# A change to a kernel

A Trainium2 kernel in Tile. Each change is traced through the code before it is run; then its result is given, and at the end why.

## The inputs

From the reference program:

~~~python
D_MODEL = 1024
BATCH = 1
SEQ = 512
DEPTH = 1
HEAD_DIM = 64
N_HEADS_MOBA = 8
N_HEADS_SB = 8
WIDTH_MOBA = N_HEADS_MOBA * HEAD_DIM
WIDTH_SB = N_HEADS_SB * HEAD_DIM
MOBA_BLOCK = 256
MOBA_TOPK = 3
MOBA_Q_CHUNK = 16
SB_Q_BLOCK = 128
REL_BUCKETS = 32
REL_MAX_DIST = 128
NORM_EPS = 1e-6
NEG_INF = -1e30
PROJ_SPLITS = [WIDTH_MOBA] * 4 + [WIDTH_SB] * 4 + [D_MODEL] * 2
IN_WIDTH = sum(PROJ_SPLITS)
SPLIT_POINTS = [int(c) for c in np.cumsum(PROJ_SPLITS)[:-1]]
kernel_name = "hybrid_moba_stickbreaking_block"
_drawn_inputs = setup_inputs
def setup_inputs(seed: int = 0) -> dict:
    key = jax.random.key(seed)
    ks = jax.random.split(key, 10)
    f32 = jnp.float32
    x = jax.random.normal(ks[0], (BATCH, SEQ, D_MODEL), f32)
    norm_w = 1.0 + 0.02 * jax.random.normal(ks[1], (DEPTH, D_MODEL), f32)
    w_in = jax.random.normal(ks[2], (DEPTH, D_MODEL, IN_WIDTH), f32) * D_MODEL ** -0.5
    merge_gate_b = 0.01 * jax.random.normal(ks[3], (DEPTH, 2 * D_MODEL), f32)
    q_norm_w = 1.0 + 0.02 * jax.random.normal(ks[4], (DEPTH, HEAD_DIM), f32)
    k_norm_w = 1.0 + 0.02 * jax.random.normal(ks[5], (DEPTH, HEAD_DIM), f32)
    rel_bias = 0.2 * jax.random.normal(ks[6], (N_HEADS_MOBA, REL_BUCKETS), f32)
    w_up_moba = jax.random.normal(ks[7], (DEPTH, WIDTH_MOBA, D_MODEL), f32) * WIDTH_MOBA ** -0.5
    w_up_sb = jax.random.normal(ks[8], (DEPTH, WIDTH_SB, D_MODEL), f32) * WIDTH_SB ** -0.5
    w_out = jax.random.normal(ks[9], (DEPTH, D_MODEL, D_MODEL), f32) * D_MODEL ** -0.5
    return {"x": x, "norm_w": norm_w, "w_in": w_in, "merge_gate_b": merge_gate_b,
            "q_norm_w": q_norm_w, "k_norm_w": k_norm_w, "rel_bias": rel_bias,
            "w_up_moba": w_up_moba, "w_up_sb": w_up_sb, "w_out": w_out}
def setup_inputs(seed=0):
    import zlib
    import numpy as np
    out = dict(_drawn_inputs(seed))
    spreads = {}
    factors = {'norm_w': 7.659,
     'merge_gate_b': 42.633,
     'q_norm_w': 8.0,
     'k_norm_w': 8.0,
     'rel_bias': 6.823}
    for name, (base, spread) in spreads.items():
        noise = np.random.default_rng([zlib.crc32(name.encode()), seed]).standard_normal(out[name].shape)
        drawn = base * np.exp(spread * noise) if base else spread * noise
        out[name] = __import__('jax').numpy.asarray(drawn.astype(out[name].dtype))
    for name, factor in factors.items():
        out[name] = (out[name] * factor).astype(out[name].dtype)
    return out
~~~

## The kernel

This version passes the check below. Parts that the changes do not touch are left out, as marked.

~~~python
from contextlib import ExitStack, nullcontext
import numpy as np
import concourse.bass as bass
import concourse.tile as tile
from concourse import mybir
from concourse._compat import with_exitstack
F32 = mybir.dt.float32
F32R = mybir.dt.float32r
BF16 = mybir.dt.bfloat16
AF = mybir.ActivationFunctionType
ALU = mybir.AluOpType
AX = mybir.AxisListType
P = 128
S = 512
HS = S // 2
D = 1024
KT = D // P
NT = S // P
H = 8
HD = 64
BUCKETS = 32
MAX_DIST = 128
EPS = 1e-6
BIG = 1e30
TW = S + P
SM = 32
WARM = 9
BLK = [0, 4, 7, 9, 10]
PQ = BLK[-1] * 32
TERMS = {"T1": ("11", "12"), "T2": ("22", "T1"), "T3": ("22", "12"), "T4": ("21", "T2")}
BLOCKS = [b + h for b in ("11", "21", "12", "22") for h in "ab"]
OUT = [b + h for b in ("11", "21", "T2", "T1", "T3", "22", "T4") for h in "ab"]
# ... lines 33 to 47 stand in the diff
    V, A, G, T = nc.vector, nc.scalar, nc.gpsimd, nc.tensor
    PSUM = bass.MemoryType.PSUM
    cp = ctx.enter_context(tc.tile_pool(name="cp", bufs=1))
    wp = ctx.enter_context(tc.tile_pool(name="wp", bufs=3))
    xp = ctx.enter_context(tc.tile_pool(name="xp", bufs=8))
    vp = ctx.enter_context(tc.tile_pool(name="vp", bufs=8))
    gp = ctx.enter_context(tc.tile_pool(name="gp", bufs=30))
    tp = ctx.enter_context(tc.tile_pool(name="tp", bufs=4))
    dp = ctx.enter_context(tc.tile_pool(name="dp", bufs=1, space=bass.MemoryType.DRAM))
    pp = ctx.enter_context(tc.tile_pool(name="pp", bufs=2, space=PSUM))
    BANKS = {"pj": 2, "s": 6}
    def bank(tag, name):
        return pp.tile([P, S], F32, tag=tag, bufs=BANKS[tag], name=name)
    def slot(name, dt=F32):
        return gp.tile([P, S], dt, tag="g", name=name)
    x0 = cp.tile([P, SM + S], F32, name="x0")
    raw0 = wp.tile([P, 1024], F32, tag="wr", bufs=3, name="wr0")
    nc.sync.dma_start(x0[:, :SM + P], xT[:, :SM + P])
    nc.scalar.dma_start(raw0[:, :S], w[0][:, :S])
    warm = tp.tile([P, P], BF16, tag="sx", bufs=2, name="warm")
    V.memset(warm, 0.0)
    half = cp.tile([P, NT], F32, name="half")
    G.memset(half, -0.5)
    spare = cp.tile([P, NT], F32, name="spare")
    A.activation(spare, half, AF.Copy)
    e_dr = dp.tile([H, TW], F32, name="e_dr")
    rb = cp.tile([H, BUCKETS], F32, name="rb")
    sm = x0[:, :SM]
    nw, mb, qw, kw = sm[:, 0:8], sm[:, 8:24], sm[:, 24:25], sm[:, 25:26]
# ... lines 77 to 102 stand in the diff
            for n in range(2):
                for name in names:
                    if n == 0:
                        sums[name] = vp.tile([P, H // 2, 2, P], F32, tag="v", name=name).rearrange("p a b d -> p (a b d)")
                    blk = TERMS[name[:2]][n]
                    src = sums[blk + name[2]] if blk[0] == "T" else w[WO + BLOCKS.index(blk + name[2])]
                    nc.gpsimd.dma_start(sums[name], src, **({"accum_op": ALU.add} if n else {}))
    count = [0]
    def load_w():
        while len(ahead) < 3 and count[0] < len(stream):
            ahead.append(fetch_w(count[0]))
            count[0] += 1
        return ahead.pop(0)
    def fetch_w(c):
        cuts = ((0, 512), (512, 1024)) if c < 2 else ((0, 1024),)
        item = stream[c]
# ... lines 119 to 125 stand in the diff
                    raw_x(2 * c)
                if a or c:
                    nc.sync.dma_start(raw[:, a:b], src[:, a:b])
                if a == 0 and c < 4:
                    for k in (0, 1) if c == 0 else (2 * c + 1,):
                        raw_x(k)
        hi = wp.tile([P, 1024], F32R, tag="wh", name=f"wh{c}")
        lo = wp.tile([P, 1024], F32R, tag="wl", name=f"wl{c}")
        if c == 0:
            low[c] = load_x(0)
        for a, b in cuts:
            A.activation(hi[:, a:b], raw[:, a:b], AF.Copy)
            with tc.issue_after(low[0]) if c == 0 else nullcontext():
                low[c] = V.tensor_tensor(lo[:, a:b], raw[:, a:b], hi[:, a:b].bitcast(F32), op=ALU.subtract).ins
        return hi, lo
    xH, xL = [], []
    xraw = {}
    def raw_x(k):
# ... lines 144 to 146 left out
        else:
            xraw[k] = slot(f"xr{k}")
# ... lines 149 to 151 left out
    def load_x(k):
        raw = xraw[k]
        h = xp.tile([P, S], F32R, tag="xh", name=f"xh{k}")
        l = xp.tile([P, S], F32R, tag="xl", name=f"xl{k}")
        if k == 0:
            for cs in (slice(0, P), slice(P, S)):
                V.tensor_scalar(h[:, cs], raw[:, cs], nw[:, k:k + 1], None, op0=ALU.mult)
        else:
            A.activation(h, raw, AF.Copy, scale=nw[:, k:k + 1])
        last = V.scalar_tensor_tensor(l, raw, nw[:, k:k + 1], h.bitcast(F32), op0=ALU.mult, op1=ALU.subtract)
# ... lines 162 to 165 left out
    for i in range(WARM):
        T.matmul(pw.rearrange("p (i t) -> p i t", t=P), warm, warm.unsqueeze(1).to_broadcast([P, NT, P]),
                 start=True, stop=True)
    GROUPS = (("s", "s", "s", "s"), ("s", "s", "pj", "pj"))
    end, guard = [None], [None]
    def mm3(ps, aH, aL, bH, bL, start, stop, on=False):
        with tc.issue_after(guard[0]) if guard[0] and start else nullcontext():
            T.matmul(ps, aH, bL, start=start, stop=False, skip_group_check=on)
        T.matmul(ps, aL, bH, start=False, stop=False, skip_group_check=on)
        end[0] = T.matmul(ps, aH, bH, start=False, stop=stop, skip_group_check=on).ins
    def section_tc(group, name, first=False, hooks=None):
        ps = [bank(GROUPS[group][t], f"{name}{t}") for t in range(NT)]
        for c in range(4):
            hi, lo = load_w()
            if first:
                for k in (2 * c, 2 * c + 1)[c == 0:]:
                    load_x(k)
            if first and c == 0:
                opening(ps, hi, lo)
            for kk, t in steps(c) if not first or c else ():
                k = 2 * c + kk
                cs = slice(kk * S, (kk + 1) * S)
                ts = slice(t * P, (t + 1) * P)
                mm3(ps[t], xH[k][:, ts], xL[k][:, ts], hi[:, cs], lo[:, cs], k == 0, k == KT - 1)
            if hooks and c in hooks:
                hooks[c]()
        return ps
    def section_k(hooks):
        psr = bank("pj", "psR")
        ps = [bank(GROUPS[1][t], f"ka{t}") for t in range(NT)]
        w_of = [load_w()]
        for c in range(4):
            tiles = ((0, range(3)), (1, range(3)), (0, (3,)), (1, (3,))) if c == 0 else ((c, range(NT)),) if c > 1 else ()
            for n, (cc, ts_of) in enumerate(tiles):
# ... lines 200 to 212 stand in the diff
        for k in range(2):
            for n, (x, y) in enumerate(((xH, hi), (xL, hi), (xH, lo))):
                for t in range(NT):
                    T.matmul(ps[t], x[k][:, t * P:(t + 1) * P], y[:, k * S:(k + 1) * S],
                             start=(k == 0 and n == 0), stop=False)
    def steps(c, n=NT):
        if c == 3:
            return [(kk, i) for i in range(n) for kk in range(2)]
        return [(kk, i) for kk in range(2) for i in range(n)]
    last = {}
    ss = cp.tile([P, 2, NT], F32, name="ss")
    r = cp.tile([P, NT], F32, name="r")
    ms = cp.tile([P, NT], F32, name="ms")
    ones = cp.tile([P, P], F32R, name="ones")
    spare_ones = cp.tile([P, P], F32, name="spare_ones")
    G.memset(spare_ones, 1.0)
    A.activation(ones, spare_ones, AF.Copy)
    def row_norm():
        for t in range(NT):
            for m in range(2):
                xn = slot(f"xn{t}{m}")
                nc.sync.dma_start(xn, x[t * P:(t + 1) * P, m * S:(m + 1) * S])
                A.activation(xn, xn, AF.Square, accum_out=ss[:, m, t:t + 1])
        with tc.issue_after(last["table"]):
            G.tensor_tensor(ms, ss[:, 0, :], ss[:, 1, :], op=ALU.add)
        G.tensor_scalar(ms, ms, 1.0 / D, EPS, op0=ALU.mult, op1=ALU.add)
        G.tensor_tensor(r, ms, half, op=ALU.pow)
    begin = cp.tile([P, S], F32, name="begin")
    G.memset(begin, 0.0)
    G.affine_select(out=begin, in_=begin, pattern=[[-1, S]], compare_op=ALU.not_equal, fill=1.0, base=S - P - 1,
                    channel_multiplier=1)
    oms = [cp.tile([P, n + 1], F32, name=f"om{n}{i}") for i, n in enumerate((P, 2 * P, S, S))]
    for om in oms:
        G.memset(om[:, om.shape[1] - 1:], 1.0)
    e_sb = cp.tile([H, TW], F32, name="e_sb")
    G.memset(e_sb, BIG)
    def bias_table():
        for b, m, n in _t5_runs():
            last["table"] = G.tensor_scalar(e_sb[:, m:m + n], rb[:, b:b + 1].to_broadcast([H, n]), -1.0, 1.0,
# ... lines 252 to 258 stand in the diff
    V.tensor_tensor(rr[1], r, rr[0].bitcast(F32), op=ALU.subtract)
    diag = [slot(f"diag{n}", F32R) for n in range(2)]
    eye = begin[:, S - P - 1:S - 1]
    V.tensor_tensor(diag[0].rearrange("p (t q) -> p t q", t=NT), eye.unsqueeze(1).to_broadcast([P, NT, P]),
                    rr[0].bitcast(F32).unsqueeze(2).to_broadcast([P, NT, P]), op=ALU.mult)
    for t in range(NT):
        A.activation(diag[1][:, t * P:(t + 1) * P], eye, AF.Copy, scale=rr[1][:, t:t + 1])
    def spread_rows(ps):
        T.matmul(ps, ones, diag[1], start=True, stop=False)
        T.matmul(ps, ones, diag[0], start=False, stop=True)
        A.activation(R, ps, AF.Copy)
    def normalize(k):
        raw = xraw[k]
        V.scalar_tensor_tensor(raw, raw, nw[:, k:k + 1], R, op0=ALU.mult, op1=ALU.mult)
        A.activation(xH[k], raw, AF.Copy)
        V.tensor_tensor(xL[k], raw, xH[k].bitcast(F32), op=ALU.subtract)
    mixed = {}
    def mix_x(k):
        a, b = xraw[k], xraw[k + 4]
        left, right = slice(0, HS), slice(HS, S)
        V.tensor_tensor(b[:, right], a[:, right], b[:, right], op=ALU.subtract)
        V.tensor_tensor(a[:, right], a[:, left], a[:, right], op=ALU.subtract)
        V.tensor_tensor(a[:, left], b[:, right], a[:, left], op=ALU.subtract)
        V.tensor_tensor(b[:, left], b[:, left], a[:, left], op=ALU.add)
        h = tp.tile([P, 4 * PQ], F32R, tag="pt", bufs=4, name=f"mx{k}")
        if k < 2:
            l = tp.tile([P, 4 * PQ], F32R, tag="turned", bufs=2, name=f"ml{k}")
            l = [l[:, n * S:(n + 1) * S] for n in range(2)]
        else:
            l = [tp.tile([P, S], F32R, tag=("p3", "sx")[n], bufs=2, name=f"ml{k}{n}") for n in range(2)]
        for n, raw in enumerate((a, b)):
            hi, lo = h[:, n * S:(n + 1) * S], l[n]
            A.activation(hi, raw, AF.Copy)
            V.tensor_tensor(lo, raw, hi.bitcast(F32), op=ALU.subtract)
            for cs, name in ((left, ("S2", "S4")[n]), (right, ("S3", "S1")[n])):
                mixed[name, k] = hi[:, cs], lo[:, cs]
# ... lines 295 to 298 left out
    def blocks(a):
        return a.rearrange("p (i t) -> p i t", t=P)
    def mirror(a):
        return blocks(a)[:, :, ::-1]
    def head_norm(ps, name, after=None, behind=None):
        st = tp.tile([P, NT, H], F32, tag="st", bufs=2, name=f"{name}st")
        for t in range(NT):
            sq = tp.tile([P, S], F32, tag="sx", bufs=2, name=f"{name}sq{t}")
            A.activation(sq, ps[t], AF.Square)
            V.reduce_sum(st[:, t, :], sq.rearrange("p (h d) -> p h d", h=H), axis=AX.X)
            with tc.issue_after(after) if after else nullcontext():
                G.tensor_scalar(st[:, t, :], st[:, t, :], ms[:, t:t + 1], None, op0=ALU.add)
            last[name] = after = G.tensor_tensor(st[:, t, :], st[:, t, :], half[:, :1].to_broadcast([P, H]),
                                                 op=ALU.pow).ins
            if behind and t in behind:
                after = behind[t](after)
        return st
    def head_rows(ps, name, st):
        rows = []
        for t in range(NT):
            n = slot(f"{name}n{t}")
            V.tensor_tensor(n.rearrange("p (h d) -> p h d", h=H), ps[t].rearrange("p (h d) -> p h d", h=H),
# ... lines 321 to 331 stand in the diff
            tr = vp.tile([P, H // 2, 2, P], F32, tag="v", name=f"{name}t{half}")
            tr = tr.rearrange("p a b d -> p (a b d)").rearrange("p (k i r) -> p k i r", k=8, i=NT)
            for i in range(NT):
                V.transpose(tr[:, :, i, :], rows[i][:, half * 256:(half + 1) * 256].rearrange("p (k c) -> p k c", k=8))
            for a in range(4):
                nc.sync.dma_start(bass.AP(tensor=dr.tensor, offset=dr.offset + half * 256 * S + a * P,
                                          ap=[[S, 32], [32 * S, 8], [1, P]]),
# ... lines 339 to 369 stand in the diff
        with tc.issue_after(low[count[0] - 2]):
            rows = head_rows(ps, name, st[name])
        flipped[name] = flip(rows, name)
    flipped, raws = {}, {}
# ... lines 374 to 381 stand in the diff
                                                   spread(ps_qa, "qa"))})
    home = ["s"]
    def chunk_ct(name):
        hi, lo = load_w()
        ps = bank(home[0], name)
        for k in range(KT):
            ks = slice(k * P, (k + 1) * P)
            mm3(ps, hi[:, ks], lo[:, ks], xH[k], xL[k], k == 0, k == KT - 1)
        return ps
    def scores(br, p, q, k, res):
        (qh, ql), (kh, kl) = q[p], k[p]
        for grp in ((3,), (2,), (1, 0)):
            ps = [bank("s", f"s{br}{2 * p + b}{grp[0]}") for b in range(2)]
            c = 0
            for i in grp:
                n = (i + 1) * P
                for m, (x, y) in enumerate(((qh, kl), (ql, kh), (qh, kh))):
                    for b in range(2):
                        o = slice(b * HD, (b + 1) * HD)
                        T.matmul(ps[b][:, c:c + n], x[o, i * P:(i + 1) * P], y[o, :n], start=m == 0, stop=m == 2)
                for b in range(2):
                    res[2 * p + b][i] = ps[b][:, c:c + n]
                c += n
    def softmax(h, sc, rows, bias, tiles):
        for i in tiles:
            n = (i + 1) * P
            p = tp.tile([P, n], F32, tag=f"p{i}", bufs=2, name=f"pa{h}{i}")
            m = tp.tile([P, 3], F32, tag="m", bufs=8, name=f"m{h}{i}")
            V.tensor_tensor_reduce(p, sc[i], bias[:, S - n:], scale=1.0, scalar=3e38, op0=ALU.add,
# ... lines 411 to 417 stand in the diff
        for i in tiles:
            n = (i + 1) * P
            z = sc[i]
            om = oms[i]
            e = om.shape[1]
            with tc.issue_after(evicted[-1]):
                A.activation(om[:, e - 1 - n:e - 1], z, AF.Sigmoid, scale=-1.0)
            p = tp.tile([P, n], F32, tag=f"p{i}", bufs=2, name=f"pb{h}{i}")
            A.activation(p, z, AF.Sigmoid)
            sx = tp.tile([P, S], F32, tag="sx", bufs=2, name=f"sx{h}{i}")
            V.tensor_tensor_scan(sx[:, n - 1::-1] if n == S else sx[:, :n][:, ::-1], om[:, e - n:][:, ::-1],
                                 begin[:, S - n:][:, ::-1], 0.0, op0=ALU.mult, op1=ALU.add)
            V.tensor_tensor(p, p, sx[:, :n], op=ALU.mult)
            rows[i] = p
    def turn(br, h, rows):
        turned = tp.tile([P, 4, BLK[-1], 32], F32, tag="turned", bufs=2, name=f"turned{br}{h}")
        for i in (3, 2, 1, 0):
            for j in range(0, i + 1, 2):
                n = min(2, i + 1 - j)
                step = (BLK[j + 1] - 1 - BLK[j]) if n == 2 else 1
                at = BLK[j] + i - j
                V.transpose(turned[:, :, at:at + (n - 1) * step + 1:step, :].rearrange("p q j r -> p j q r"),
                            rows[i][:, j * P:(j + n) * P].rearrange("p (j q c) -> p j q c", j=n, q=4))
        return turned
    def put(br, h, turned):
        dr = dp.tile([P, 4 * PQ], F32, tag="pd", bufs=4, name=f"pd{br}{h}")
# ... lines 444 to 448 left out
    def get(br, h, dr):
        pt = tp.tile([P, 4 * PQ], F32, tag="pt", bufs=4, name=f"pt{br}{h}")
        nc.scalar.dma_start(pt, dr)
        return pt
    ocol = {}
    def weighted(tag, br, p, vv, pts):
        po = bank(tag, f"po{br}{p}")
        for j in reversed(range(NT)):
            for b in range(2):
                o, c = slice(b * HD, (b + 1) * HD), (2 * p + b) * HD
                src = pts[b].rearrange("p (a n) -> p a n", a=4)[:, :, BLK[j] * 32:BLK[j + 1] * 32]
                with tc.issue_after(end[0]):
                    guard[0] = T.matmul(po[o, :].rearrange("p (a n) -> p a n", a=4)[:, :, j * 32:],
                                        vv[j][:, c:c + HD], src, start=j == NT - 1, stop=j == 0,
                                        skip_group_check=True).ins
        ocol[br, p] = u = slot(f"o{br}{p}")
# ... lines 465 to 480 stand in the diff
        g = slot(f"gl{i}")
        evicted.append(A.activation(g, ps, AF.Sigmoid, bias=mb[:, i:i + 1]).ins)
        gates[i] = g
    for i, word in enumerate(FRONT):
        f_g(int(word.split(":")[1]))
        if i == 0:
            norm(ps_ka, "ka", after=summed[0])
# ... lines 488 to 494 stand in the diff
        elif i == 3:
            spread(ps_ka, "ka")
            mix_x(3)
# ... lines 498 to 504 stand in the diff
            for kk, t in ([(kk, t) for kk in range(2) for t in range(2)] if c == 0 else
                          [(kk, t) for t in range(2) for kk in range(2)]):
# ... lines 507 to 521 stand in the diff
            A.activation(v_of["a"][t], X[t], AF.Copy)
        product(Y, s4, True)
        top = [slot(f"vb{t}") for t in range(2)]
        for t in range(2):
            A.activation(top[t], Y[t], AF.Copy)
# ... lines 527 to 538 stand in the diff
        Y = [bank("s", f"vw{t}") for t in range(2)]
        product(Y, s1, True)
        for t in range(2):
# ... lines 542 to 552 stand in the diff
        oH[br, p] = slot(f"oh{br}{p}", F32R)
        oL[br, p] = slot(f"ol{br}{p}", F32R)
        A.activation(oH[br, p], u, AF.Copy)
# ... lines 556 to 579 stand in the diff
        yL.append(xp.tile([P, S], F32R, tag="xl", name=f"yl{n}"))
        part(yH[n], yL[n], g, slice(0, HS))
    def part(hi, lo, raw, cs, at=None):
        at = at or cs
        A.activation(hi[:, at], raw[:, cs], AF.Copy)
        V.tensor_tensor(lo[:, at], raw[:, cs], hi[:, at].bitcast(F32), op=ALU.subtract)
    def sums_21(k):
        d, a, b = gates[k], gates[8 + k], gates[12 + k]
        V.tensor_tensor(d[:, :HS], a[:, :HS], a[:, HS:], op=ALU.subtract)
        V.tensor_tensor(a[:, HS:], a[:, HS:], b[:, HS:], op=ALU.subtract)
        V.tensor_tensor(a[:, :HS], a[:, HS:], a[:, :HS], op=ALU.subtract)
        sH.append(slot(f"sh{k}", F32R))
        sL.append(slot(f"sl{k}", F32R))
        part(sH[k], sL[k], a, slice(0, S))
    def sum_4(k):
        a, b = gates[8 + k], gates[12 + k]
        V.tensor_tensor(b[:, :HS], b[:, :HS], a[:, :HS], op=ALU.add)
        part(yH[k], yL[k], b, slice(0, HS), slice(HS, S))
    def split_3(k):
# ... lines 599 to 611 stand in the diff
        return PAIRS[m][0], 2 * PAIRS[m][1] + b
    def finish(m, tag="s"):
        br, p = PAIRS[m]
# ... lines 615 to 621 stand in the diff
        if m > 1:
            finish(m - 2, "pj")
        for b in range(2):
            h = 2 * p + b
# ... lines 626 to 646 stand in the diff
    A22 = [(yH[k + 4][:, right], yL[k + 4][:, right]) for k in range(4)]
    S4 = [(yH[k][:, right], yL[k][:, right]) for k in range(4)]
    def rows_of(r, c, t):
        return slice((2 * r + t) * P, (2 * r + t + 1) * P), slice(c * S, (c + 1) * S)
    def residual(r, c):
        res = []
        for t in range(2):
            res.append(slot(f"xres{r}{c}{t}"))
            nc.sync.dma_start(res[t], x[rows_of(r, c, t)])
        return res
    def store(res, r, c, late=True):
        for t in range(2):
            ts, ms = rows_of(r, c, t)
            if late:
                nc.gpsimd.dma_start(res[t], x[ts, ms], accum_op=ALU.add)
            nc.sync.dma_start(out[ts, ms], res[t])
    def take(ps, name):
        res = [slot(f"{name}{t}") for t in range(2)]
        for t in range(2):
            A.activation(res[t], ps[t], AF.Copy)
        return res
    def add(res, a, b, op=ALU.add):
        for t in range(2):
            V.tensor_tensor(res[t], a[t], b[t], op=op)
    X, Z = ([bank("s", f"{n}{t}") for t in range(2)] for n in ("ox", "oz"))
    product(X, A11, True)
    for k in range(4):
        sums_21(k)
        if k == 1:
            r11 = take(X, "r11")
# ... lines 677 to 686 left out
    Y = [bank("s", f"oy{t}") for t in range(2)]
# ... lines 688 to 701 left out
    last = bank("pj", "last")
    parts = ((0, X[0], 0, S), (1, X[1], 0, HS), (1, last, HS, S))
    for c in range(2):
        hi, lo = load_w()
        for t, ps, a, b in parts:
            for kk in range(2):
                k = 2 * c + kk
                ts, cs = slice(t * P, (t + 1) * P), slice(kk * S + a, kk * S + b)
                mm3(ps[:, :b - a], A22[k][0][:, ts], A22[k][1][:, ts], hi[:, cs], lo[:, cs], ps is last and k == 0,
                    k == 3, True)
            if c:
                V.tensor_tensor(r21[t][:, a:b], ps[:, :b - a], r21[t][:, a:b], op=ALU.add)
# ... lines 714 to 721 left out
    edges = [0] + [int(m) for m in np.flatnonzero(np.diff(bucket)) + 1] + [S]
    return [(int(bucket[a]), a, b - a) for a, b in zip(edges, edges[1:])]
def _layout(x, norm_w, w_in, merge_gate_b, q_norm_w, k_norm_w, rel_bias, w_up_moba, w_up_sb, w_out):
    x2 = np.ascontiguousarray(x[0])
    xT = x2.T.reshape(KT, P, S).transpose(1, 0, 2).reshape(P, KT * S)
    win = w_in[0]
    parts = []
    def rows(a):
        parts.append(a.reshape(-1, 2, P, S).transpose(0, 2, 1, 3).reshape(-1, P, 1024))
    def cols(a):
        parts.append(a.reshape(KT, P, -1, P).transpose(2, 1, 0, 3).reshape(-1, P, 1024))
    def cut(c, n=S):
# ... lines 734 to 744 stand in the diff
            cols(cut(first[kind] + int(i) * P, P))
    parts.append(ub)
    for m in range(2):
        rows(w_out[0][:, m * S:(m + 1) * S])
    w = np.ascontiguousarray(np.concatenate(parts, axis=0))
    small = np.zeros((P, SM), np.float32)
    small[:, 0:8] = norm_w[0].reshape(KT, P).T
    small[:, 8:24] = merge_gate_b[0].reshape(16, P).T
    small[:, 24] = np.tile(q_norm_w[0], 2)
    small[:, 25] = np.tile(k_norm_w[0], 2)
    xT = np.ascontiguousarray(np.concatenate([small, xT], axis=1))
    return {"x": x2, "xT": xT, "w": w, "rel": np.ascontiguousarray(rel_bias)}
def kernel(**inputs):
# ... lines 758 to 763 left out
    for name, a in arrays.items():
        feeds[f"in_{name}"] = a
        args.append(nc.dram_tensor(f"in_{name}", a.shape, mybir.dt.from_np(a.dtype), kind="ExternalInput").ap())
    args.append(nc.dram_tensor("out_y", (S, D), F32, kind="ExternalOutput").ap())
# ... lines 768 to 771 left out
~~~

## The check

Each version is built for the chip and then run in the instruction-level simulator with its race detector on. The run must end, and the outputs must be finite and agree with the reference within bounds. A version can fail by a data race, a semaphore race, a deadlock, NaN or inf, wrong values, a read of memory that it has not written, or a refusal by the build. The simulator fills memory that was never written with NaN and refuses most reads of bytes that still belong to an earlier tile. Tile gives a tile its slot at its first write; tiles of one tag take their slots in the order in which the code first writes them, while other ready work may be reordered; a deadlock over slots is found when the kernel is built.

## Change 1, to the kernel above

~~~diff
--- before.py
+++ after.py
@@ -33,15 +33,16 @@
 SUMS = {(4, 1): ("T1a",), (5, 1): ("T1b",), (6, 1): ("T2a",)}
 Y_SUMS = {0: ("T2b",), 2: ("T3a", "T3b"), 5: ("T4a", "T4b")}
 FRONT = ("g:0", "g:1", "g:2", "g:3", "g:4", "g:5", "g:6")
-FILLS = ("q:0", "k:0", "za:0", "",
-         "za:1", "q:1", "g:7", "",
-         "k:1", "za:2", "g:8", "",
-         "q:2", "za:3", "g:9", "",
-         "k:2", "q:3", "zb:0", "g:10",
-         "zb:1", "k:3", "up:0", "g:11",
-         "zb:2", "g:12", "up:1", "g:13",
-         "zb:3", "g:14", "up:2", "up:3",
-         "g:15")
+MIDDLE = ("g:7",)
+FILLS = (("za:0", "za:1"),
+         ("za:2", "g:8"),
+         ("za:3", "g:9"),
+         ("zb:0", "g:10"),
+         ("zb:1", "g:11", "g:12"),
+         ("zb:2", "up:0", "g:13"),
+         ("zb:3", "up:1", "g:14"),
+         ("g:15", "up:2"),
+         ("up:3",))
 @with_exitstack
 def hybrid_layer(ctx: ExitStack, tc: tile.TileContext, x, xT, w, rel, out):
     nc = tc.nc
@@ -77,26 +78,29 @@
     ahead, low, sums = [], {}, {}
     turn_of = cp.tile([1, 1], F32, name="turn_of")
     WO = w.shape[0] - len(BLOCKS)
-    WV, VOUT = 8, [("v", b + h) for b in ("11", "22", "T2", "21", "T3", "T1", "T4") for h in "ab"]
-    stream = list(range(WV)) + list(range(16, 16 + len(FRONT))) + VOUT + list(range(16 + len(FRONT), WO)) + OUT
+    BASE = {"v": 8, "q": 16}
+    ORDER = {"v": ("11", "22", "T2", "21", "T3", "T1", "T4"), "q": ("11", "22", "T2", "T1", "21", "T3", "T4")}
+    VOUT, QOUT = ([(kind, b + h) for b in ORDER[kind] for h in "ab"] for kind in "vq")
+    WF = 24 + len(FRONT)
+    stream = list(range(8)) + list(range(24, WF)) + VOUT + QOUT[:-2] + [WF] + QOUT[-2:] + list(range(WF + 1, WO)) + OUT
     def block(name, base):
         return w[base + BLOCKS.index(name)]
-    def load_v(name, part, after):
-        t = vp.tile([P, H // 2, 2, P], F32, tag="v", name=f"v{name}{part}").rearrange("p a b d -> p (a b d)")
-        sums["v", name + part] = t
+    def load_sum(kind, name, part, after):
+        t = vp.tile([P, H // 2, 2, P], F32, tag="v", name=f"{kind}{name}{part}").rearrange("p a b d -> p (a b d)")
+        sums[kind, name + part] = t
         with tc.issue_after(after):
-            return nc.gpsimd.dma_start(t, block(TERMS[name][0] + part, WV)).ins
-    def add_v(name, part, after):
+            return nc.gpsimd.dma_start(t, block(TERMS[name][0] + part, BASE[kind])).ins
+    def add_sum(kind, name, part, after):
         if name == "T4":
-            sums["v", "T4" + part] = sums["v", "T2" + part]
+            sums[kind, "T4" + part] = sums[kind, "T2" + part]
         two = TERMS[name][1] if name != "T4" else "21"
-        src = sums["v", two + part] if two[0] == "T" else block(two + part, WV)
+        src = sums[kind, two + part] if two[0] == "T" else block(two + part, BASE[kind])
         with tc.issue_after(after):
-            return nc.gpsimd.dma_start(sums["v", name + part], src, accum_op=ALU.add).ins
-    def each(step, names, after):
+            return nc.gpsimd.dma_start(sums[kind, name + part], src, accum_op=ALU.add).ins
+    def each(step, kind, names, after):
         for name in names:
             for half in "ab":
-                after = step(name, half, after)
+                after = step(kind, name, half, after)
         return after
     def sum_w(names, done):
         with tc.issue_after(G.tensor_copy(turn_of, done[:1, :1].bitcast(F32)).ins):
@@ -119,7 +123,7 @@
         if item in sums:
             raw = sums[item]
         else:
-            src = w[item] if isinstance(item, int) else block(item[1], WV) if item[0] == "v" else block(item, WO)
+            src = w[item] if isinstance(item, int) else block(item[1], BASE[item[0]]) if isinstance(item, tuple) else block(item, WO)
             raw = wp.tile([P, 1024], F32, tag="wr", bufs=3, name=f"wr{c}") if c else raw0
             for a, b in cuts:
                 if a == 0 and 0 < c < 4:
@@ -200,13 +204,13 @@
                 if cc == len(w_of):
                     w_of.append(load_w())
                 hi, lo = w_of[cc]
-                for kk, t in ([(kk, t) for t in ts_of for kk in range(2)] if cc == 3 else
-                              [(kk, t) for kk in range(2) for t in ts_of]):
+                for at, (kk, t) in enumerate([(kk, t) for t in ts_of for kk in range(2)] if cc == 3 else
+                                             [(kk, t) for kk in range(2) for t in ts_of]):
                     k = 2 * cc + kk
                     cs, ts = slice(kk * S, (kk + 1) * S), slice(t * P, (t + 1) * P)
                     mm3(ps[t], xH[k][:, ts], xL[k][:, ts], hi[:, cs], lo[:, cs], k == 0, k == KT - 1)
-                if c == 0 and n == 0:
-                    spread_rows(psr)
+                    if c == 0 and n == 1 and at == 0:
+                        spread_rows(psr)
             hooks[c]()
         return ps
     def opening(ps, hi, lo):
@@ -252,7 +256,7 @@
                                             op0=ALU.mult, op1=ALU.mult).ins
         nc.gpsimd.dma_start(e_dr, e_sb)
     ps_qa = section_tc(0, "qa", first=True, hooks={0: bias_table, 3: row_norm})
-    loaded = each(load_v, ("T1", "T2"), G.tensor_scalar(ms, ms, HD * EPS, None, op0=ALU.mult).ins)
+    loaded = each(load_sum, "v", ("T1", "T2"), G.tensor_scalar(ms, ms, HD * EPS, None, op0=ALU.mult).ins)
     R = cp.tile([P, S], F32, name="R")
     rr = [cp.tile([P, NT], dt, name=f"rr{n}") for n, dt in enumerate((F32R, F32))]
     A.activation(rr[0], r, AF.Copy)
@@ -321,11 +325,6 @@
                             st[:, t, :].unsqueeze(2).to_broadcast([P, H, HD]), op=ALU.mult)
             rows.append(n)
         return rows
-    def split(ps, name, scale):
-        hi, lo = slot(f"{name}h", F32R), slot(f"{name}l", F32R)
-        A.activation(hi, ps, AF.Copy, scale=scale)
-        V.scalar_tensor_tensor(lo, ps, scale, hi.bitcast(F32), op0=ALU.mult, op1=ALU.subtract)
-        return hi, lo
     def flip(rows, name):
         dr = dp.tile([S, S], F32, name=f"{name}dr")
         for half in range(2):
@@ -339,31 +338,33 @@
                                   tr[a * 32:(a + 1) * 32].rearrange("c k i r -> c k (i r)"))
         return dr
     def fetch(dr, name):
-        res = []
+        if name[1] == "a":
+            res = [slot(f"{name}T{p}") for p in range(H // 2)]
+        else:
+            two = [vp.tile([P, H // 2, 2, P], F32, tag="v", name=f"{name}T{t}").rearrange("p a b d -> p (a b d)")
+                   for t in range(2)]
+            res = [two[p // 2][:, p % 2 * S:(p % 2 + 1) * S] for p in range(H // 2)]
         for p in range(H // 2):
-            res.append(slot(f"{name}T{p}"))
             with tc.issue_after(summed[-1]):
                 nc.gpsimd.dma_start(res[p], dr[p * P:(p + 1) * P, :])
         return res
     def by_block(a):
         return a.rearrange("p i (a r) -> p i a r", a=4)
-    def split_flipped(raws, name):
-        res = []
-        for p, raw in enumerate(raws):
-            hi, lo = slot(f"{name}{p}h", F32R), slot(f"{name}{p}l", F32R)
-            src = raw.rearrange("p (a i r) -> p i a r", a=4, i=NT)
-            h, l = (by_block(blocks(x)) for x in (hi, lo))
-            if name == "qa":
-                whole = slot(f"{name}{p}")
-                A.activation(by_block(mirror(whole)), src, AF.Copy, scale=nqk)
-                src, h, l = whole, hi, lo
-            A.activation(h, src, AF.Copy)
-            V.tensor_tensor(l, src, h.bitcast(F32), op=ALU.subtract)
-            res.append((hi, lo))
-        return res
+    def split_flipped(name, p):
+        raw = raws[name][p]
+        hi, lo = slot(f"{name}{p}h", F32R), slot(f"{name}{p}l", F32R)
+        src = raw.rearrange("p (a i r) -> p i a r", a=4, i=NT)
+        h, l = (by_block(blocks(x)) for x in (hi, lo))
+        if name == "qa":
+            whole = slot(f"{name}{p}")
+            A.activation(by_block(mirror(whole)), src, AF.Copy, scale=nqk)
+            src, h, l = whole, hi, lo
+        A.activation(h, src, AF.Copy)
+        V.tensor_tensor(l, src, h.bitcast(F32), op=ALU.subtract)
+        parts[name, p] = hi, lo
     nqk = cp.tile([P, 1], F32, name="nqk")
     G.tensor_scalar(nqk, qw, -HD ** 0.5, kw, op0=ALU.mult, op1=ALU.mult)
-    st, qa, ka, summed = {}, [], [], []
+    st, parts, summed = {}, {}, []
     def norm(ps, name, **order):
         st[name] = head_norm(ps, name, **order)
     def spread(ps, name):
@@ -374,8 +375,8 @@
     def bring(name):
         raws[name] = fetch(flipped[name], name)
     ps_ka = section_k({0: lambda: norm(ps_qa, "qa", after=loaded, behind={
-                                           1: lambda after: each(add_v, ("T1",), after),
-                                           3: lambda after: summed.append(each(load_v, ("T3",), each(add_v, ("T2",), after)))}),
+                                           1: lambda after: each(add_sum, "v", ("T1",), after),
+                                           3: lambda after: summed.append(each(load_sum, "v", ("T3",), each(add_sum, "v", ("T2",), after)))}),
                                        1: lambda: (normalize(0), normalize(1)),
                                        2: lambda: (normalize(2), normalize(3)),
                                        3: lambda: (normalize(4), normalize(5), normalize(6), normalize(7),
@@ -411,7 +412,10 @@
                                    op1=ALU.min, accum_out=m[:, 0:1])
             A.activation(p, p, AF.Exp, bias=m[:, 0:1], scale=-1.0, accum_out=m[:, 1:2])
             V.reciprocal(m[:, 2:3], m[:, 1:2])
-            V.tensor_scalar(p, p, m[:, 2:3], None, op0=ALU.mult)
+            if i > 1:
+                A.activation(p, p, AF.Copy, scale=m[:, 2:3])
+            else:
+                V.tensor_scalar(p, p, m[:, 2:3], None, op0=ALU.mult)
             rows[i] = p
     evicted = []
     def stick(h, sc, rows, bias, tiles):
@@ -465,16 +469,12 @@
         dst, z = (by_block((mirror if br == "a" else blocks)(x)) for x in (u, zr[br, p]))
         V.tensor_tensor(dst, po.rearrange("p (a i r) -> p a i r", a=4, i=4).rearrange("p a i r -> p i a r"), z,
                         op=ALU.mult)
-    zr, qb, kb = {}, [], []
+    zr = {}
     def f_z(br, p):
         ps = chunk_ct(f"z{br}{p}")
         zr[br, p] = slot(f"z{br}{p}")
         A.activation(zr[br, p], ps, AF.Sigmoid)
         V.tensor_tensor(zr[br, p], ps, zr[br, p], op=ALU.mult)
-    def f_q(p):
-        qb.append(split(chunk_ct(f"qb{p}"), f"qb{p}", HD ** -0.5))
-    def f_k(p):
-        kb.append(split(chunk_ct(f"kb{p}"), f"kb{p}", 1.0))
     gates = {}
     def f_g(i):
         ps = chunk_ct(f"gl{i}")
@@ -488,7 +488,7 @@
             mix_x(0)
         elif i == 1:
             mix_x(1)
-            summed.append(each(add_v, ("T3",), last["ka"]))
+            summed.append(each(add_sum, "v", ("T3",), last["ka"]))
         elif i == 2:
             bring("qa")
             mix_x(2)
@@ -498,7 +498,8 @@
         elif i == 4:
             bring("ka")
         elif i == 5:
-            qa.extend(split_flipped(raws["qa"], "qa"))
+            split_flipped("qa", 0)
+            split_flipped("qa", 1)
     def product(ps, a, start):
         for c in range(2):
             hi, lo = load_w()
@@ -507,15 +508,15 @@
                 k = 2 * c + kk
                 ts, cs = slice(t * P, (t + 1) * P), slice(kk * S, (kk + 1) * S)
                 mm3(ps[t], a[k][0][:, ts], a[k][1][:, ts], hi[:, cs], lo[:, cs], start and k == 0, k == 3, True)
+    a11, a12 = ([(xH[k + d][:, :HS], xL[k + d][:, :HS]) for k in range(4)] for d in (0, 4))
+    a22 = [(xH[k + 4][:, HS:], xL[k + 4][:, HS:]) for k in range(4)]
+    s1, s2, s3, s4 = ([mixed[f"S{n}", k] for k in range(4)] for n in (1, 2, 3, 4))
     def values():
         v_of = {}
         for br in "ab":
             two = [vp.tile([P, H // 2, 2, P], F32, tag="v", name=f"v{br}s{t}").rearrange("p a b d -> p (a b d)")
                    for t in range(2)]
             v_of[br] = [two[t // 2][:, t % 2 * S:(t % 2 + 1) * S] for t in range(NT)]
-        a11, a12 = ([(xH[k + d][:, :HS], xL[k + d][:, :HS]) for k in range(4)] for d in (0, 4))
-        a22 = [(xH[k + 4][:, HS:], xL[k + 4][:, HS:]) for k in range(4)]
-        s1, s2, s3, s4 = ([mixed[f"S{n}", k] for k in range(4)] for n in (1, 2, 3, 4))
         X, Z, Y = ([bank("s", f"v{n}{t}") for t in range(2)] for n in "xzy")
         product(X, a11, True)
         for t in range(2):
@@ -527,12 +528,14 @@
         product(X, s2, False)
         for t in range(2):
             V.tensor_tensor(top[t], top[t], X[t], op=ALU.subtract)
-        each(add_v, ("T4",), last["ka"])
+        summed.append(each(add_sum, "v", ("T4",), last["ka"]))
         product(Z, a12, True)
         for t in range(2):
             V.tensor_tensor(v_of["a"][t], Z[t], v_of["a"][t], op=ALU.add)
-        ka.extend(split_flipped(raws["ka"], "ka"))
+        split_flipped("ka", 0)
+        split_flipped("ka", 1)
         product(X, s3, False)
+        summed.append(each(add_sum, "q", ("T1",), each(load_sum, "q", ("T1",), summed[-1])))
         low_b = [slot(f"vc{t}") for t in range(2)]
         for t in range(2):
             A.activation(low_b[t], X[t], AF.Copy)
@@ -542,11 +545,48 @@
             V.tensor_tensor(v_of["b"][2 + t], Y[t], low_b[t], op=ALU.subtract)
         for t in range(2):
             V.tensor_tensor(v_of["b"][t], Y[t], top[t], op=ALU.add)
+        summed.append(each(add_sum, "q", ("T2",), each(load_sum, "q", ("T2",), summed[-1])))
         product(X, a22, False)
         for t in range(2):
             A.activation(v_of["a"][2 + t], X[t], AF.Copy)
         return v_of
     v_of = values()
+    def rows_b():
+        X, Y, Z = ([bank("s", f"q{n}{t}") for t in range(2)] for n in "xyz")
+        q, k = ([slot(f"{n}r{t}") for t in range(NT)] for n in "qk")
+        product(X, a11, True)
+        for t in range(2):
+            A.activation(q[t], X[t], AF.Copy, scale=HD ** -0.5)
+        product(Y, s4, True)
+        for t in range(2):
+            A.activation(k[t], Y[t], AF.Copy)
+        product(X, s2, False)
+        for t in range(2):
+            V.tensor_tensor(k[t], k[t], X[t], op=ALU.subtract)
+        Y = [bank("s", f"qw{t}") for t in range(2)]
+        product(Y, s1, True)
+        summed.append(each(load_sum, "q", ("T3",), summed[-1]))
+        for t in range(2):
+            A.activation(k[2 + t], Y[t], AF.Copy)
+        for t in range(2):
+            V.tensor_tensor(k[t], Y[t], k[t], op=ALU.add)
+        summed.append(each(add_sum, "q", ("T4",), each(add_sum, "q", ("T3",), summed[-1])))
+        product(Z, a12, True)
+        for t in range(2):
+            V.scalar_tensor_tensor(q[t], Z[t], HD ** -0.5, q[t], op0=ALU.mult, op1=ALU.add)
+        product(X, s3, False)
+        for t in range(2):
+            V.tensor_tensor(k[2 + t], k[2 + t], X[t], op=ALU.subtract)
+        home[0] = "pj"
+        f_g(7)
+        flipped["kb"] = flip(k, "kb")
+        product(X, a22, False)
+        for t in range(2):
+            A.activation(q[2 + t], X[t], AF.Copy, scale=HD ** -0.5)
+        bring("kb")
+        flipped["qb"] = flip(q, "qb")
+        bring("qb")
+    rows_b()
     oH, oL = {}, {}
     def split_o(br, p):
         u = ocol[br, p]
@@ -556,24 +596,36 @@
         V.tensor_tensor(oL[br, p], u, oH[br, p].bitcast(F32), op=ALU.subtract)
     yH, yL = [], []
     sH, sL, s3 = [], [], []
-    def up(br, c):
+    def up(br, c, done=None):
         hi, lo = load_w()
         us = [bank(home[0] if br == "a" or 2 * c + u > 5 else "s", f"y{br}{2 * c + u}") for u in range(2)]
-        order = [(u, p) for u in range(2) for p in range(4)]
-        if br == "b" and c == 0:
-            order.sort(key=lambda at: (max(at[1], 1), at))
-        for u, p in order:
+        def inner(u, p):
             ks = slice((u * 4 + p) * P, (u * 4 + p + 1) * P)
             mm3(us[u], hi[:, ks], lo[:, ks], oH[br, p], oL[br, p], p == 0, p == 3)
-        for u, ps in enumerate(us):
+        def close(u):
             n = 2 * c + u
             g = gates[n if br == "a" else 8 + n]
-            V.tensor_tensor(g, ps, g, op=ALU.mult)
+            V.tensor_tensor(g, us[u], g, op=ALU.mult)
             if br == "b":
                 V.tensor_tensor(g, g, gates[n], op=ALU.add)
                 split_y(n)
                 if n in Y_SUMS:
                     sum_w(Y_SUMS[n], yH[n])
+        if done is None:
+            for u in range(2):
+                for p in range(4):
+                    inner(u, p)
+                close(u)
+            return
+        for ps in ((0, 1), (2,)):
+            for u in range(2):
+                for p in ps:
+                    inner(u, p)
+        def rest():
+            for u in range(2):
+                inner(u, 3)
+                close(u)
+        done.append(rest)
     def split_y(n):
         g = gates[8 + n]
         yH.append(xp.tile([P, S], F32R, tag="xh", name=f"yh{n}"))
@@ -599,13 +651,13 @@
         t = slot(f"s3{k}", F32R)
         s3.append((t[:, :HS], t[:, HS:]))
         part(*s3[k], gates[k], slice(0, HS))
-    make = {"za": lambda i: f_z("a", i), "zb": lambda i: f_z("b", i), "q": f_q, "k": f_k, "g": f_g,
-            "up": lambda i: up("a", i)}
-    fills = [[(kind, int(i)) for kind, i in (word.split(":") for word in part.split())] for part in FILLS]
-    def fill(tag="pj"):
-        home[0] = tag
-        for kind, i in fills.pop(0):
-            make[kind](i)
+    make = {"za": lambda i: f_z("a", i), "zb": lambda i: f_z("b", i), "g": f_g, "up": lambda i: up("a", i)}
+    fills = [list(part) for part in FILLS]
+    def fill(m):
+        if fills[m]:
+            kind, i = fills[m].pop(0).split(":")
+            home[0] = "s" if kind == "up" else "pj"
+            make[kind](int(i))
     PAIRS = [("a", p) for p in range(H // 2)] + [("b", p) for p in range(H // 2)]
     done = {}
     def head(m, b):
@@ -615,7 +667,7 @@
         weighted(tag, br, p, v_of[br], [done.pop((m, b)) for b in range(2)])
         split_o(br, p)
     for m, (br, p) in enumerate(PAIRS):
-        q, k = (qa, ka) if br == "a" else (qb, kb)
+        q, k = ([parts[f"{n}{br}", i] if (f"{n}{br}", i) in parts else None for i in range(H // 2)] for n in "qk")
         sc, rw = {h: [None] * NT for h in (2 * p, 2 * p + 1)}, {h: [None] * NT for h in (2 * p, 2 * p + 1)}
         with tc.issue_after(end[0]):
             scores(br, p, q, k, sc)
@@ -626,21 +678,31 @@
             bias = load_bias(h) if br == "a" else None
             (softmax if br == "a" else stick)(h, sc[h], rw[h], bias, (3, 2, 1, 0))
             done[m, b] = put(br, h, turn(br, h, rw[h]))
-            fill()
+            fill(m)
             if not b:
                 done[m, 0] = get(*head(m, 0), done[m, 0])
-        for b in range(2):
-            if not b:
-                done[m, 1] = get(*head(m, 1), done[m, 1])
-            if (m, b) in SUMS:
-                sum_w(SUMS[m, b], done[m, b])
-            fill("pj" if (b or not fills[1]) and m < 7 else "s")
-    fill()
-    for m in (6, 7):
-        finish(m)
-    assert not fills
-    for c in range(4):
-        up("b", c)
+        done[m, 1] = get(*head(m, 1), done[m, 1])
+        if (m, 1) in SUMS:
+            sum_w(SUMS[m, 1], done[m, 1])
+        if m < 2:
+            for n in "qk":
+                split_flipped(n + "a", 2 + m)
+        elif 2 < m < 7:
+            for n in "qk":
+                split_flipped(n + "b", m - 3)
+        fill(m)
+    fill(8)
+    assert not any(fills)
+    finish(6, "pj")
+    begun = []
+    for c in range(2):
+        up("b", c, begun)
+    finish(7, "pj")
+    up("b", 2, begun)
+    for rest in begun:
+        rest()
+    home[0] = "pj"
+    up("b", 3)
     left, right = slice(0, HS), slice(HS, S)
     A11 = [(yH[k][:, left], yL[k][:, left]) for k in range(4)]
     A12 = [(yH[k + 4][:, left], yL[k + 4][:, left]) for k in range(4)]
@@ -734,11 +796,11 @@
         return win[:, c:c + n]
     def ups(a):
         return a.reshape(4, P, 4, 2, P).transpose(2, 1, 3, 0, 4).reshape(4, P, 1024)
-    for c in (0, 512, 1024, 3072):
+    for c in (0, 512, 1024, 3072, 2048, 2560):
         rows(cut(c))
     ua, ub = ups(w_up_moba[0]), ups(w_up_sb[0])
-    first = {"za": 1536, "g": 4096, "q": 2048, "k": 2560, "zb": 3584}
-    for kind, i in (word.split(":") for word in " ".join(FRONT + FILLS).split()):
+    first = {"za": 1536, "g": 4096, "zb": 3584}
+    for kind, i in (word.split(":") for part in (FRONT, MIDDLE) + FILLS for word in part):
         if kind == "up":
             parts.append(ua[int(i):int(i) + 1])
         else:
~~~

### Trace

1. The hunks in order.
   - Constants: `MIDDLE`, and `FILLS` becomes nine tuples without q/k words.
   - `load_sum`/`add_sum` take a kind; `BASE`, `ORDER`, `QOUT` and `stream` change (tag "v", DRAM `w`).
   - `fetch_w`: source block by kind.
   - `section_k`: `spread_rows(psr)` moves after the first `mm3` of trip n == 1.
   - `split` goes; `fetch` puts branch b into two "v" tiles; `split_flipped` works per pair into `parts`.
   - `softmax`: the scaling of tiles 2 and 3 goes to ScalarE.
   - `f_q`/`f_k` go; `values` gains q sums; new `rows_b` (tags "s", "g", "v" among others).
   - `up` may leave a tail in `done`; `fill(m)` and the main loop are reordered; tail order is new; the host layout's `rows` loop gains columns 2048 and 2560.

2. Weight order. `rows_b` multiplies by 11, 22, T2, T1, 21, T3, then `f_g(7)`, then T4. `ORDER["q"]` is the same list, and `QOUT[:-2] + [WF] + QOUT[-2:]` puts g:7 after twelve items, two per product. On the host, v occupies items 8..15, q/k 16..23, FRONT 24..30 and g:7 item 31 = `WF`. Agrees.

3. Is a sum registered before it is prefetched? `load_w` runs two items ahead. ("q","T2a") is item 4 of QOUT, fetched when item 2 is loaded, and `load_sum` for T2 stands in `values`. T3a is item 10, fetched when item 8 (21a) is loaded; T3 and T4 are registered before `product(Z, a12, True)`. T4 adds into the T2 tiles after T2's splits stand in the code. Closed.

4. Arithmetic. q[0..1] = 11 part, then plus Z, each scaled by `HD ** -0.5`; q[2..3] = X after T4, scaled. k[0..1] = Y(s4) − X + Y(s1); k[2..3] = Y(s1) − X after s3. These are the sums that `values` forms for v, with column blocks 2048 and 2560. Correct.

5. Layout of flipped b rows. `flip` writes row half·256 + 32k + c, column 128a + 32i + r, for token 128i + 32a + r. `split_flipped` reads "p (a i r) -> p i a r" and writes i, a, r. No mirror for qb, and `weighted` mirrors only br == "a". Consistent.

6. Tag "v", 8 slots. After `values`: va 2, vb 2, qT1 2, qT2 2 = 8. qT3 takes T1's slots, whose splits precede it. kb t0, t1 take T3's, kbT0 and kbT1 take T4's, qb t take kb t's, qbT take qb t's once written out. Full at 8. `sum_w(("T1a",))` at m = 4 is written before the pair-1 split that frees kbT0 and qbT0, but that split is ScalarE and VectorE work needing no such slot. No cycle is shown in this tag.

7. PSUM "s", 6 banks, in `rows_b`: X 2, Y 2, then qw 2, and Z first written after them takes the old Y once k[0..1] are copied. Fits.

8. `parts` is rebound to a tuple near the end, after the last `split_flipped`. Harmless. `A.activation(p, p, AF.Copy, scale=m[:, 2:3])` uses a [P,1] pointer scale, which the Trainium skill allows an ACTIVATE.

9. Tag "g": 30 slots, `bufs=30`, unchanged. Everything made by `slot(...)` counts: gates, zr, ocol, oH, oL, and the hi/lo splits. First calibrate on the old code at the end of m = 6: gates 0..13 = 14; oH/oL of the four a pairs = 8; oH/oL of b0 = 2; zr b1, b2 = 2; split b3 = 4. That is exactly 30. zb:3 came only at m = 7, after `scores` had consumed the b3 splits.

10. The new code, early. In `rows_b`: gates 0..6 = 7; T2, T3 of qa and ka = 4; splits of pairs 0, 1 = 8; q and k rows 8; gl7 1: 28. Fits. End of m = 3: gates 0..10 (11), oH/oL a0, a1 (4), zr a2, a3, b0 (3), split b0 (4) = 22. End of m = 5: gates 0..13 (14), oH/oL a 8, zr b0, b1, b2 (3), split b2 (4) = 29. Still fits.

11. The new code, m = 6. `scores` consumes b2: 25. `finish(4, "pj")` makes oH/oL b0 and frees zr b0: 26. `fill(6)` in b = 0 takes "zb:3": 27. "up:1" multiplies gates in place and frees nothing, as oH/oL of branch a are still read by up:2 and up:3. Then `split_flipped(n + "b", m - 3)` needs qb3h, qb3l, kb3h, kb3l. The first three reach 30. kb3l is the 31st: 14 + 8 + 2 + 3 + 4 = 31. The third fill, "g:14", would be the 32nd.

12. Can anything free a slot before kb3l is written?
   - zr b1 is released by `finish(5)`, whose `u = slot(...)` is first written after kb3l in the same tag, so it waits behind it.
   - oH/oL b0 are read by `up("b", ...)`, after the loop.
   - oH/oL a need up:2 and up:3. These write "s" banks, which come behind the "s" banks of `scores` for m = 7. That `scores` starts with `(qh, kl)`, which is kb3l itself.
   - All 14 gates are read again in `up("b", ...)`; the hi tiles of q and k b3 and qb3l await the same `scores`; zr b2 and b3 await later finishes.

   So kb3l waits for a release that waits for kb3l.

13. Could a left-out line relieve this? An unseen user of "g" only adds tiles; the release of each counted tile is set by its later printed readers. The old code's fit at exactly 30 supports the count.

14. Remaining places. The `up("b", c, begun)` tails hold six "s" banks for c = 0..2, while `finish` 6 and 7 use "pj". up b3 takes "pj" for n = 6, 7. The first Y_SUMS call now comes in `rest`, before up b3 prefetches only 11a and 11b of OUT. No further fault.

15. Weighing. The values, layouts and weight order hold. The one fault is certain on every schedule: 31 live tiles in the 30 slots of "g" at the last branch b split in m = 6, with every release behind that write. The cycle is over slots, so it should be found at build, as a deadlock.

Verdict before the run: it deadlocks (chance of passing: 6 in 100).

### Result

The version deadlocked.

~~~text
DeadlockException: Deadlock detected!
Tile kb3l_3027 (needed by I-3029, InstTensorTensor from kernel.py::363) is waiting for a slot of tag 'g' of pool 'gp' (bufs=30); all of that tag's slots are held by gl0_634, gl10_2350, gl11_2546, gl12_2593, gl13_2827, gl1_698, gl2_743, gl3_795, gl4_866, gl5_907, gl6_952, gl7_1513, gl8_1960, gl9_2160, kb3h_3026, oha0_2015, oha1_2205, oha2_2403, oha3_2636, ohb0_2870, ola0_2016, ola1_2206, ola2_2404, ola3_2637, olb0_2871, qb3h_3022, qb3l_3023, zb1_2474, zb2_2707, zb3_2941.
Tile gl15_3150 (needed by I-3151, InstMatmult from kernel.py::177) is waiting for a slot of tag 'pj' of pool 'pp' (bufs=2); all of that tag's slots are held by gl14_3036, pob1_3093.
Tile wh64_3217 (needed by I-3219, InstActivation from kernel.py::141) is waiting for a slot of tag 'wh' of pool 'wp' (bufs=3); all of that tag's slots are held by wh61_2984, wh62_3032, wh63_3146.
Tile wr67_3326 (needed by I-3327, InstDMACopy from kernel.py::132) is waiting for a slot of tag 'wr' of pool 'wp' (bufs=3); all of that tag's slots are held by wr64_3215, wr65_3251, wr66_3300.
If the tiles on a line above must be live at the same time, raise bufs= for their tag or give some of them another tag.
  line 830, in kernel: with tile.TileContext(nc) as tc:
~~~

## Trying a fix

Steps 11 and 12 found it: `kb3l` waits while `gl0` to `gl13`, eight `oha`/`ola`, `ohb0`, `olb0`, `zb1` to `zb3` and three b3 splits fill g's 30 slots. A repair must keep `zb:3` and `g:14` behind the `scores` of m = 7; reordering `FILLS` suffices.

~~~diff
--- before.py
+++ after.py
@@ -41,6 +41,6 @@
          ("zb:1", "g:11", "g:12"),
          ("zb:2", "up:0", "g:13"),
-         ("zb:3", "up:1", "g:14"),
-         ("g:15", "up:2"),
+         ("up:1", "up:2"),
+         ("zb:3", "g:14", "g:15"),
          ("up:3",))
 @with_exitstack
~~~

At the b3 splits tag g now holds 14 + 8 + 2 + 2 + 4 = 30. The `scores` of m = 7 leaves 26, `finish(5)` 27, and `zb:3`, `g:14`, `g:15` bring 30; `up:3` frees eight before `finish(6)`. The host layout follows `FILLS`. `up:1` takes two s banks one head earlier, after the first head's `stick` empties three. The chief risk is a zero margin, and a tail fault that the deadlock hid. Chance of passing: 82 in 100.

The patched version passed the check.

The pass confirms that the new `FILLS` order fits the 30 slots of tag "g"; the patched version was not run on a chip. It cures the fault for the check. It gives up "zb:3" and "g:14" as fills of m = 6. The try's "A repair must keep `zb:3` and `g:14` behind" overstates: another tag or a larger `bufs` could also supply room.

## Why change 1 failed

The check states the rule that decides: a tile takes its slot at its first write, and tiles of one tag are first written in code order. A release cannot help a waiting write when the work that makes it must itself wait for that write, through its data or through that order. Before the change, "zb:3" was not written until the b3 splits could go, so tag "g" reached its limit without passing it.

On a chip. The build stops while the instructions are being ordered, so no program exists and nothing reaches a chip.

The trace in hindsight. Step 11 decided it with its count of 31, and step 12 with the order of the releases; both hold, and so do the counts of steps 9 and 10.

Step 13 reasoned about left-out lines; the holder list shows no unseen user of "g" at the stop.

The deadlock alone could not test steps 2, 4 and 5 or the banks of step 14, since nothing ran. The patched version keeps the lines of steps 3 to 5, and takes its weights in a new order from `FILLS` on both the kernel and the host side. Its pass supports those steps and the tail of step 14. One detail of step 14 is off: the load in `up("b", 2, begun)` already fetches 11a of `OUT`, and the load in `up("b", 3)` fetches only 11b. The conclusion stands, since the first item of `OUT` that needs a `Y_SUMS` call is T2b, which is fetched later.

To carry over. When a change reorders the first writes or the last uses of tiles that share one slot tag, recount the live tiles at the fullest point against `bufs`. Where the count passes `bufs`, check whether some holder's last use can run without waiting for the write that needs the extra slot, through its data or through the order of a tag.
